# A change to a kernel

A Trainium2 kernel in raw Bass. Each change is traced through the code before it is run; then its result is given, and at the end why.

## The inputs

From the reference program:

~~~python
D_MODEL = 1024
BATCH = 1
SEQ = 512
DEPTH = 1
DEC_BATCH = 8
DEC_SEQ = 4
PAST_LEN = 2048
PAGE_SIZE = 128
SSD_HEADS = 8
SSD_HEAD_DIM = 64
SSD_INNER = SSD_HEADS * SSD_HEAD_DIM
SSD_GROUPS = 2
SSD_STATE = 128
SSD_CONV = 4
SSD_CHUNK = 128
CONV_DIM = SSD_INNER + 2 * SSD_GROUPS * SSD_STATE
ATT_HEADS = 8
ATT_HEAD_DIM = 64
ATT_INNER = ATT_HEADS * ATT_HEAD_DIM
IDX_HEADS = 8
IDX_DIM = 64
TOPK_MAX = 256
Q_BLOCK = 128
N_BUCKETS = 32
MAX_DISTANCE = 128
MEM_TOKENS = 256
MEM_HEADS = 4
MEM_HEAD_DIM = 128
MEM_INNER = MEM_HEADS * MEM_HEAD_DIM
PEER_HEADS = 8
PEER_KEYS = 128
PEER_EXPERTS = PEER_KEYS * PEER_KEYS
PEER_HALF = 128
PEER_QDIM = 2 * PEER_HALF
PEER_TOPK = 16
PEER_BLOCK = 128
MIX_WIDTH = SSD_INNER + ATT_INNER
IN_SPLITS = (SSD_INNER, CONV_DIM, SSD_HEADS, ATT_INNER, ATT_INNER, ATT_INNER, IDX_HEADS * IDX_DIM, IDX_DIM, IDX_HEADS)
IN_COLS = sum(IN_SPLITS)
ALPHA = (2.0 * DEPTH) ** 0.25
BETA = (8.0 * DEPTH) ** -0.25
LN_EPS = 1e-5
~~~

The reference program's inputs, by name, type and shape:

~~~text
x_prompt: float32 [1, 512, 1024]
mem_prompt: float32 [1, 256, 1024]
x_sample: float32 [8, 4, 1024]
cache_k: float32 [161, 128, 8, 64]
cache_v: float32 [161, 128, 8, 64]
cache_kidx: float32 [161, 128, 64]
cache_mem_k: float32 [8, 256, 4, 128]
cache_mem_v: float32 [8, 256, 4, 128]
state_ssm: float32 [8, 8, 64, 128]
state_conv: float32 [8, 3, 1024]
page_table: int32 [8, 16]
w_in: float32 [1024, 3664]
conv_w: float32 [4, 1024]
conv_b: float32 [1024]
dt_bias: float32 [8]
a_log: float32 [8]
d_skip: float32 [8]
ssd_norm_w: float32 [512]
rel_bias: float32 [32, 8]
w_out: float32 [1024, 1024]
ln1_g: float32 [1024]
ln1_b: float32 [1024]
w_cq: float32 [1024, 512]
w_ck: float32 [1024, 512]
w_cv: float32 [1024, 512]
w_co: float32 [512, 1024]
ln2_g: float32 [1024]
ln2_b: float32 [1024]
peer_wq: float32 [1024, 2048]
peer_subkeys: float32 [8, 2, 128, 128]
peer_u: float32 [16384, 1024]
peer_v: float32 [16384, 1024]
ln3_g: float32 [1024]
ln3_b: float32 [1024]
~~~

## The kernel

This version passes the check below. Parts that the changes do not touch are left out, as marked.

~~~python
import itertools
from contextlib import ExitStack
import numpy as np
import concourse.bass as bass
from concourse import mybir
F32 = mybir.dt.float32
F32R = mybir.dt.float32r
I32 = mybir.dt.int32
U32 = mybir.dt.uint32
ALU = mybir.AluOpType
ACT = mybir.ActivationFunctionType
AX_X = mybir.AxisListType.X
P = 128
D = 1024
KD = D // P
SEQ, NB, TS = 512, 8, 4
NS = NB * TS
NT = SEQ + NS
HALF = NT // 2
NTILE = SEQ // P + 1
STILE = NTILE - 1
H, HD = 8, 64
CONV = 1024
NPAGE, PAGE = 16, 128
PAST = NPAGE * PAGE
NKEY = PAST + NS
NBUCKET = 32
KV_RING, KV_STEP = 12, 256
MH, MD, MEM = 4, 128, 256
# ... lines 30 to 38 left out
S_KI, S_DT, S_WI, NSMALL = 0, 64, 72, 80
# ... lines 40 to 44 left out
PART = 512 + NS
# ... lines 46 to 62 left out
    def __call__(self, ins, sem=None):
        sem = self.own if sem is None else sem
        self.count_up(ins, sem)
        self.eng.wait_ge(sem, self.count[id(sem)])
class Ctx:
    def __init__(self, nc, A):
        self.nc, self.A = nc, A
        self.stack, self.sems = ExitStack(), []
        self.psum = self.stack.enter_context(nc.psum_tensor("psum", [P, 8, 512], F32))
        self.bank = [self.psum[:, i] for i in range(8)]
    def pair(self, i):
        return self.psum[:, 2 * i:2 * i + 2, 0:HALF]
    def keep(self, stack, name, shape, side="left"):
        return stack.enter_context(self.nc.sbuf_tensor(name, shape, F32, side=side))
    def sem(self, name, software_dma=False):
        s = self.nc.alloc_semaphore(name)
        if not software_dma:
            self.sems.append(s)
        return s
# ... lines 82 to 104 left out
    V, nk, last = c.nc.vector, (t + 1) * P, min(256, SEQ // 4) // 8
# ... lines 106 to 119 left out
def load_unit(c, eng, n):
# ... lines 121 to 124 left out
    for j in range(pages):
        at = (g * (NB // 2) + b) * NPAGE + q * pages + j
        page = eng.value_load(c.ptab[0:1, at:at + 1], min_val=0, max_val=src.shape[0] - 1)
        eng.dma_start(kv_slot(c, n)[:, j * 512:(j + 1) * 512],
                      src[bass.ds(page, 1)].rearrange("a p n -> p (a n)")).then_inc(c.kv_in[n % KV_RING], 16)
# ... lines 130 to 132 left out
        half = slice(HD * (b % 2), HD * (b % 2) + HD)
# ... lines 134 to 136 left out
def stage_front(c):
    nc, A, bank = c.nc, c.A, c.bank
    RING = 3
    NROWS = (NB + 1) * (TS + 3)
    with ExitStack() as es:
        def sb(name, shape, dt=F32):
            return es.enter_context(nc.sbuf_tensor(name, shape, dt))
# ... lines 144 to 183 left out
        NKC, HB, HT = PAST // 512, NB // 2, H * TS
# ... lines 185 to 198 left out
        x_in = [c.sem(f"x_in{k}") for k in range(KD)]
# ... lines 200 to 226 left out
        at = {name: g for g, name in enumerate(slots)}
# ... lines 228 to 232 left out
        with nc.Block() as block:
            @block.sync
            def _(sp):
# ... lines 236 to 245 left out
                for k in range(KD):
                    sp.dma_start(xT[:, k], A["xT"][:, k]).then_inc(x_in[k], 16)
# ... lines 248 to 286 left out
                sp.wait_ge(ix["idx_mm"], 2 * (NKC + 1))
# ... lines 288 to 298 left out
                sp.wait_ge(c.ki_in, 16 * KIDX_SP * NPAGE)
                sp.wait_ge(s["store"], 32)
            @block.tensor
            def _(pe):
# ... lines 303 to 315 left out
                def small():
                    dst = [take(("small", q)) for q in range(2)]
                    pe.wait_ge(f["wsmall_in"], 16)
                    for k in range(KD):
                        pe.wait_ge(x_in[k], 16)
# ... lines 321 to 325 left out
                def small_rows():
                    dst = take(("smallrow",))
                    pe.wait_ge(f["emptied"], at[("small", 1)] + 1)
# ... lines 329 to 388 left out
                def turn(t):
# ... lines 390 to 395 left out
                    ins.then_inc(s["tr_mm"], 1)
# ... lines 397 to 443 left out
                def new_states():
# ... lines 445 to 448 left out
                    pe.wait_ge(s["xdd_ready"], NTILE)
# ... lines 450 to 469 left out
                def sample_index():
                    pe.wait_ge(ix["q_ready"], 1)
                    pe.wait_ge(c.ki_in, 16 * KIDX_SP * NPAGE)
                    pe.wait_ge(c.ki_in_pool, 16 * (NB - KIDX_SP) * NPAGE)
# ... lines 474 to 488 left out
                    pe.wait_ge(s["ynT_ev"], NTILE)
# ... lines 490 to 494 left out
                def sample_sums():
                    pe.wait_ge(ix["w_ready"], 1)
                    pe.wait_ge(ix["relu"], 2 * (NKC + 1))
# ... lines 498 to 576 left out
            def _(act):
# ... lines 578 to 663 left out
                def sample_past():
                    act.wait_ge(f["bias_st"], 16)
                    act.wait_ge(ix["sel_mm"], 1)
                    nc.scalar.activation(c.scores[:, 0:512], bank[4][:], ACT.Copy).then_inc(ix["past"], 1)
# ... lines 668 to 723 left out
                act.wait_ge(s["yn_ready"], NTILE)
# ... lines 725 to 743 left out
            def _(dve):
# ... lines 745 to 800 left out
                for t in range(NTILE):
# ... lines 802 to 806 left out
                    dve.wait_ge(s["tr_mm"], t + 1)
# ... lines 808 to 872 left out
                def accumulate(t):
                    nk, sc = (t + 1) * P, score[t]
                    link(V.tensor_scalar(wi, c.small[:, t, S_WI:S_WI + H], H ** -0.5, None, ALU.mult))
# ... lines 876 to 886 left out
                def sample_queries():
# ... lines 888 to 890 left out
                    for half in range(2):
                        for i in range(2):
                            lo = HD * i
                            src = (c.qiT[:, :, SEQ:NT] if i == half else c.swapped[:])[lo:lo + HD]
# ... lines 895 to 898 left out
                    link(V.tensor_tensor(wx, c.small[0:NS, STILE, S_WI:S_WI + H].unsqueeze(2)
                                         .to_broadcast([NS, H, TS]),
                                         t_sel[0:NS].unsqueeze(1).to_broadcast([NS, H, TS]), ALU.mult), ix["wx"])
                def sample_weights():
# ... lines 903 to 907 left out
                    link(V.memset(c.scores[:, 512:PART], NOT_CAUSAL))
                def sample_list():
                    dve.wait_ge(ix["sel_mm"], 1)
                    new = c.scores[P - NS:P, 512:PART]
# ... lines 912 to 914 left out
                    link(V.tensor_copy(c.left, c.scores[:, 0:PART]))
# ... lines 916 to 929 left out
            def _(pool):
# ... lines 931 to 944 left out
                pool.dma_start(A["kidx_p"].rearrange("(t p) n -> p t n", p=P),
                               c.small[:, 0:STILE, S_KI:S_KI + HD]).then_inc(store, 16)
                pool.dma_start(A["kidx_s"], c.small[0:NS, STILE, S_KI:S_KI + HD]).then_inc(store, 16)
                pool.wait_ge(c.pt_in, 16)
                pool.wait_ge(f["filled"], at[("z", 4)] + 1)
                load_kidx(c, pool, 2 * NPAGE, 4 * NPAGE, c.ki_in_pool)
# ... lines 951 to 953 left out
                load_kidx(c, pool, 4 * NPAGE, 6 * NPAGE, c.ki_in_pool)
# ... lines 955 to 957 left out
                for lo in (0, HD):
                    pool.dma_start(c.swapped[lo:lo + HD], c.qiT[HD - lo:P - lo, :, SEQ:NT]).then_inc(c.swap_in, 16)
                for j in range(5):
# ... lines 961 to 966 left out
                    if j == 0:
                        pool.wait_ge(ix["idx_mm"], 2 * (NKC + 1))
                        for n in range(5, KV_RING, 2):
# ... lines 970 to 979 left out
                pool.wait_ge(c.ki_in_pool, 16 * (NB - KIDX_SP) * NPAGE)
def stage_attention(c):
    nc, A, bank = c.nc, c.A, c.bank
    NTP = SEQ // P
    BW = 2 * P
    HT, HB = H * TS, NB // 2
    NKC = PAST // 512
    KS = KV_STEP
    NST = PAST // KS
    UP = KS // PAGE
    NP_NEW = NKC * 512
    stop_k = SAMPLE_K
    with ExitStack() as es:
        def sb(name, shape, dt=F32):
            return es.enter_context(nc.sbuf_tensor(name, shape, dt))
        T = sb("Tbias", [P, H, BW])
# ... lines 996 to 1002 stand in the diff
        scS, wk, vals = c.scores[:, 0:PART], c.left, c.vals
        mskS, eqS, preS = sb("mskS", [P, PART]), sb("eqS", [P, PART]), sb("prefixS", [P, PART])
        thr, Tb = sb("thr", [NS, 1]), sb("thr_all", [P, 1])
# ... lines 1006 to 1011 left out
        trow, oh, omask, tsum = (k_of[n] for n in ("t_rows", "bucket_keys", "out_mask", "t_sum"))
        same, earlier = k_of["same_token"], k_of["earlier_part"]
        relbS = sb("relbS", [TS * NBUCKET, H])
# ... lines 1015 to 1021 stand in the diff
                      for lo, hi in ((0, 6), (6, 10), (10, 14)))
# ... lines 1023 to 1031 stand in the diff
        def arrived(n):
            return c.kv_in[n % KV_RING], 16 * UP * (n // KV_RING + 1)
        def unit(kind, i, b):
            return (kind * 2 * NST + i) * HB + b
        def used(i):
            return (z["log_mm"], i + 1 + i // NST) if i < 2 * NST else (v_used, i - 2 * NST + 1)
        def load_units(eng, parity, first, end):
            for n in range(first + parity, end, 2):
                eng.wait_ge(*used((n - KV_RING) // HB))
                load_unit(c, eng, n)
        NU = 4 * NST * HB
        with nc.Block() as block:
            @block.sync
            def _(sp):
                sp.dma_start(packed[:], A["att_const"]).then_inc(z["c_in"], 16)
# ... lines 1047 to 1053 stand in the diff
            @block.tensor
            def _(pe):
                def qk(t, h):
                    n, half, nk = t * H + h, slice(HD * (h % 2), HD * (h % 2) + HD), (t + 1) * P
# ... lines 1058 to 1061 left out
                def attend(t, between):
                    def turn(h):
                        n = t * H + h
                        pe.wait_ge(s["exp"], n + 1)
                        if n >= 2:
                            pe.wait_ge(s["pt"], n - 1)
# ... lines 1068 to 1070 left out
                        ins.then_inc(s["tr_mm"], 1)
                    def pv(h):
                        pe.wait_ge(s["pt"], t * H + h + 1)
# ... lines 1074 to 1076 left out
                        ins.then_inc(s["pv_mm"], 1)
                    if t:
# ... lines 1079 to 1083 left out
                        pe.wait_ge(z["masked"], NKC + 1)
# ... lines 1085 to 1094 left out
                def turn_out(t):
                    pe.wait_ge(s["att"], t + 1)
                    pe.wait_ge(s["pt"], (t + 1) * H)
# ... lines 1098 to 1104 left out
                def k_step(i):
                    g, q = i // NST, i % NST
                    m = g * (NST + 1) + q
# ... lines 1108 to 1111 left out
                    near = q - (NST - 2)
# ... lines 1113 to 1117 left out
                    for k in range(4):
                        for b in range(HB):
                            kk = slot(unit(0, i, b)).rearrange("p (j k n) -> p k j n", j=UP, k=4)
# ... lines 1121 to 1124 left out
                    if q == NST - 1:
                        m += 1
                        pe.wait_ge(z["logit"], m - 1)
                        nc.tensor.matmul(bank[5 + m % 2][:, 0:NS], RB[:].rearrange("k b h t -> k (b h t)"),
                                         oh[:, 512:PART], start=True, stop=False)
                        for k in range(4):
                            ins = nc.tensor.matmul(bank[5 + m % 2][:, 0:NS],
                                                   Q[:, g, k].rearrange("p b h t -> p (b h t)"), c.kT[:, k, SEQ:NT],
# ... lines 1133 to 1139 left out
                def sample_masks(g):
                    pe.wait_ge(z["mask"], 1)
                    pe.wait_ge(z["logit"], (g + 1) * (NST + 1))
                    if g == 0:
                        pe.wait_ge(s["pt"], H)
                    else:
                        pe.wait_ge(z["pt"], 5)
                    for q in range(NKC + 1):
                        n, part = g * (NKC + 1) + q, min(q, NKC - 1)
                        if n >= 2:
                            pe.wait_ge(z["masked"], n - (q > 0))
                        w, at = (512, 0) if q < NKC else (NS, 512)
# ... lines 1152 to 1156 left out
                def sample_turn(g):
                    pe.wait_ge(z["exp"], g + 1)
                    pe.wait_ge(z["masked"], (g + 1) * (NKC + 1))
                    pe.wait_ge(z["logit"], 2 * (NST + 1))
                    for q in range(5):
                        if 5 * g + q >= 2:
                            pe.wait_ge(z["pt"], 5 * g + q - 1)
                        for k in range(4 * q, min(4 * q + 4, NPAGE + 1)):
                            m = P if k < NPAGE else NS
                            ins = nc.tensor.transpose(bank[5 + (5 * g + q) % 2][0:m, (k % 4) * P:(k % 4 + 1) * P],
                                                      LS[:, g, k * P:k * P + m], c.ident[:])
                        ins.then_inc(z["tr_mm"], 1)
                def v_step(i):
# ... lines 1170 to 1175 stand in the diff
                        for b in range(HB):
# ... lines 1177 to 1187 stand in the diff
                        ins = nc.tensor.matmul(bank[5 + 2 * g][:, k * HB * TS:(k + 1) * HB * TS], Om[:, g, k * P:(k + 1) * P], tsum[:],
                                               start=True, stop=True)
                    ins.then_inc(z["ot_mm"], 1)
                far_bias()
# ... lines 1192 to 1213 left out
                for i in range(12, 2 * NST):
# ... lines 1215 to 1217 left out
            def _(act):
                def attend(t, between={}):
                    nk = (t + 1) * P
                    def exp(h):
                        n = t * H + h
                        act.wait_ge(s["logit"], n + 1)
                        if n >= 2:
                            act.wait_ge(s["tr_mm"], n - 1)
                        nc.scalar.activation(E[:, h % 2, 0:nk], L[:, h % 2, 0:nk], ACT.Exp, scale=-1.0,
                                             bias=mx[:, t % 2, h:h + 1],
                                             accum_out=den[:, t % 2, h:h + 1]).then_inc(s["exp"], 1)
                    def spread(h):
                        n = t * H + h
                        act.wait_ge(s["tr_mm"], n + 1)
                        if n >= 2:
                            act.wait_ge(s["pv_mm"], n - 1)
                        nc.scalar.activation(PT[:, h % 2, 0:t + 1], bank[2 + h % 2][:, 0:nk].rearrange(
                            "p (k q) -> p k q", q=P), ACT.Copy).then_inc(s["pt"], 1)
                    if t >= 2:
                        act.wait_ge(s["att"], t - 1)
                    for pair in range(4):
                        exp(2 * pair)
                        exp(2 * pair + 1)
# ... lines 1241 to 1251 left out
                def logits(i):
                    g, q = i // NST, i % NST
                    m = g * (NST + 1) + q
                    act.wait_ge(z["log_mm"], m + 1)
                    dst = LS[:, g, q * KS:(q + 1) * KS]
                    if q < NST - 2:
# ... lines 1258 to 1261 left out
                    if q == NST - 1:
                        m += 1
                        act.wait_ge(z["log_mm"], m + 1)
                        nc.scalar.activation(LS[:, g, PAST:NKEY], bank[5 + m % 2][:, 0:NS],
                                             ACT.Copy).then_inc(z["logit"], 1)
                def sample_exp(g):
                    act.wait_ge(z["max"], g + 1)
                    nc.scalar.activation(LS[:, g], LS[:, g], ACT.Exp, scale=-1.0, bias=ngm[:, g:g + 1],
# ... lines 1270 to 1276 stand in the diff
                        if q < 4:
                            nc.scalar.activation(PTS[:, 4 * q:4 * q + 4],
                                                 bank[5 + n % 2][:].rearrange("p (k r) -> p k r", k=4),
                                                 ACT.Copy).then_inc(z["pt"], 1)
                        else:
                            nc.scalar.activation(PTS[0:NS, NPAGE], bank[5 + n % 2][0:NS, 0:P],
                                                 ACT.Copy).then_inc(z["pt"], 1)
                def sample_out(g):
                    act.wait_ge(z["ot_mm"], g + 1)
                    at = SEQ + HB * TS * g
                    nc.scalar.activation(c.mixedT[:, 4:8, at:at + HB * TS],
                                         bank[5 + 2 * g][:, 0:4 * HB * TS]
                                         .rearrange("p (k r) -> p k r", k=4), ACT.Copy).then_inc(z["ot"], 1)
# ... lines 1290 to 1307 left out
            def _(dve):
                V = nc.vector
                link = Link(dve, d_own)
                def sample_setup():
# ... lines 1312 to 1316 left out
                    for g in range(2):
                        at = SEQ + g * HB * TS
# ... lines 1319 to 1327 left out
                def last_rounds(first, end):
                    pick_rounds(c, link, c.sc_last[:], STILE - 1, first, end)
                def attend(t, after={}):
                    nk = (t + 1) * P
                    far = max(0, nk - BW)
                    for h in range(H):
                        n = t * H + h
                        dve.wait_ge(s["qk_mm"], n + 1)
                        if n >= 2:
                            dve.wait_ge(s["exp"], n - 1)
# ... lines 1338 to 1344 left out
                        link(V.tensor_tensor_reduce(out=by_tile(l[:, 0:nk]), in0=by_tile(l[:, 0:nk]),
                                                    in1=mask_of(c, t), scale=-1.0, scalar=3e38, op0=ALU.add,
                                                    op1=ALU.min, accum_out=mx[:, t % 2, h:h + 1]), s["logit"])
# ... lines 1348 to 1350 left out
                def scale_out(t):
                    dve.wait_ge(s["exp"], (t + 1) * H)
                    link(V.reciprocal(rden[:], den[:, t % 2]))
                    dve.wait_ge(s["pv_mm"], (t + 1) * H)
                    if t:
                        dve.wait_ge(s["attT_mm"], t)
                    link(V.tensor_tensor(o[:].rearrange("p (h d) -> p h d", h=H),
                                         bank[4][:].rearrange("p (h d) -> p h d", h=H),
                                         rden[:].unsqueeze(2).to_broadcast([P, H, HD]), ALU.mult), s["att"])
                def sample_threshold():
# ... lines 1361 to 1375 left out
                    for i, op in enumerate((ALU.is_gt, ALU.is_equal)):
# ... lines 1377 to 1379 left out
                    link(V.tensor_tensor_scan(preS[:], c.ones[:, 0:1].to_broadcast([P, PART]), eqS[:], 0.0,
# ... lines 1381 to 1388 left out
                def mask_logits(g):
                    for q in range(NKC + 1):
                        n = g * (NKC + 1) + q
                        dve.wait_ge(z["mask_mm"], n + 1)
                        w = 512 if q < NKC else NS
                        part = LS[:, g, q * 512:q * 512 + w]
                        link(V.tensor_tensor_reduce(out=part, in0=part, in1=bank[((7, 3), (6, 5))[g][q % 2]][:, 0:w], scale=-1.0,
                                                    scalar=3e38, op0=ALU.add, op1=ALU.min,
                                                    accum_out=low5[:, g, q:q + 1]), z["masked"])
                    link(V.tensor_reduce(ngm[:, g:g + 1], low5[:, g], AX_X, ALU.min), z["max"])
# ... lines 1399 to 1405 stand in the diff
                    sample_rounds(c, link, first, end)
                F = ROUNDS_IN_FRONT
                rounds(F, F + 2)
                sample_setup()
# ... lines 1410 to 1424 left out
def layer_norm(c, link, r, mv, n, gb, out, pre, sqrt_done, count, done):
    V = c.nc.vector
    for q in range(2):
        link(V.bn_stats(mv[0:n, 6 * q:6 * q + 6], r[0:n, q * 512:(q + 1) * 512]))
    link(V.bn_aggr(mv[0:n, 12:14], mv[0:n, 0:12]))
    link(V.tensor_scalar(mv[0:n, 14:15], mv[0:n, 13:14], EPS, None, ALU.add), pre)
    link.eng.wait_ge(sqrt_done, count)
# ... lines 1432 to 1437 stand in the diff
    nc, A, bank = c.nc, c.A, c.bank
    mkT, mv_ = c.mkT, c.mv
    last = NTILE - 1
    with ExitStack() as es:
        def sb(name, shape, dt=F32):
            return es.enter_context(nc.sbuf_tensor(name, shape, dt))
        w = c.G[:].rearrange("p (k n) -> p k n", k=KD)
        x = sb("x_rows", [P, 2, D])
        wcq = sb("w_cq", [P, KD, 512])
        wco = sb("w_co", [P, MH, D])
        mkS = w.rearrange("p b (h m) -> p b h m", h=MH)
        spare = c.mixedT[:].rearrange("p k n -> p (k n)")[:, 0:4 * D].rearrange("p (b m n) -> p b m n", b=4, m=2)
# ... lines 1450 to 1452 left out
        PS, oS, rdenS = sb("pT_sample", [P, 2, 2, P]), sb("o_sample", [P, 512]), sb("rden_sample", [P, 1])
# ... lines 1454 to 1459 left out
        mx, den, rden = sb("mx_m", [P, 2, MH]), sb("den_m", [P, 2, MH]), sb("rden_m", [P, MH])
        r1, r2 = sb("resid1", [P, D]), sb("resid2", [P, D])
        st1, st2 = sb("mv1", [P, 16]), sb("mv2", [P, 16])
        gb1, gb2 = sb("ln1", [P, 2, D]), sb("ln2", [P, 2, D])
        names = ("gb", "wcq", "wco", "mix", "res1", "pre1", "sqrt1", "h1", "q_mm", "q_ev", "qm", "log_mm", "max", "exp",
# ... lines 1465 to 1471 stand in the diff
            return bank[6 + h // 2][0:rows(i), (h % 2) * MEM:(h % 2 + 1) * MEM]
        with nc.Block() as block:
            @block.sync
            def _(sp):
# ... lines 1476 to 1482 stand in the diff
                sp.dma_start(wcq[:], A["w_cq"]).then_inc(s["wcq"], 16)
                rows_in(1)
                sp.dma_start(wco[:], A["w_co"]).then_inc(s["wco"], 16)
                sp.dma_start(msum[:], A["mem_sum"]).then_inc(s["sum_in"], 16)
                sp.dma_start(gb2[:], A["ln2"].to_broadcast([P, 2, D])).then_inc(s["gb"], 16)
                for i in range(2, NTILE):
                    sp.wait_ge(s["res1"], i - 1)
                    rows_in(i)
                sp.wait_ge(s["mix"], NTILE)
# ... lines 1492 to 1495 left out
                sp.wait_ge(s["q_mm"], NTILE)
                for b in range(4, NB):
                    sp.dma_start(mvS[b], A["cmv"][b].rearrange("(k p) n -> p k n", p=P)).then_inc(s["mv_rest"], 16)
                sp.wait_ge(s["log_mm"], NTILE)
# ... lines 1500 to 1502 left out
            def _(pe):
                used = itertools.count()
                def mix(i):
                    if i == 1:
                        pe.wait_ge(s["res1"], 1)
                    if i >= 2:
                        pe.wait_ge(s["q_ev"], i - 1)
# ... lines 1510 to 1520 stand in the diff
                                                   start=first, stop=end)
                    ins.then_inc(s["mix" if i < last else "mix_mm"], 1)
                def fold_mix():
# ... lines 1524 to 1527 left out
                def transpose_h(i, done):
# ... lines 1529 to 1535 left out
                    ins.then_inc(s["tr_mm"], 1)
                    return k0 + 1
                def queries(i, transposed):
# ... lines 1539 to 1544 left out
                    pe.wait_ge(s["res1"], min(i + 2, NTILE))
# ... lines 1546 to 1550 left out
                def queries_sample(transposed):
                    pe.wait_ge(s["tr"], transposed)
                    pe.wait_ge(s["q_ev"], last)
                    for k in range(KD):
                        ins = nc.tensor.matmul(bank[1][k % 4 * NS:(k % 4 + 1) * NS, :], c.hT[:, k, SEQ:NT], wcq[:, k],
# ... lines 1556 to 1562 left out
                def early_scores(j):
# ... lines 1564 to 1566 left out
                    else:
                        pe.wait_ge(s["res2"], NTILE)
# ... lines 1569 to 1571 left out
                def logits(i):
                    if i < last:
                        pe.wait_ge(s["q_ev"], i + 1)
                    if i:
                        pe.wait_ge(s["pt"], i)
# ... lines 1577 to 1598 left out
                def transpose_sample():
                    pe.wait_ge(s["exp"], NTILE)
# ... lines 1601 to 1604 left out
                def outs_sample():
                    pe.wait_ge(s["pt"], NTILE)
# ... lines 1607 to 1623 left out
                def outs(i):
                    n = rows(i)
                    pe.wait_ge(s["pt"], i + 1)
                    pe.wait_ge(s["res1"], min(i + 3, NTILE))
# ... lines 1628 to 1634 left out
                def back(i):
# ... lines 1636 to 1641 left out
                    for half in range(2):
                        for h in range(MH):
                            dst, first, end = (bank[2 + half], h == 0, h == MH - 1) if i < last else (
# ... lines 1645 to 1689 left out
            def _(act):
# ... lines 1691 to 1698 left out
                def store_hT(i):
                    n = rows(i)
                    act.wait_ge(s["tr_mm"], next(used))
# ... lines 1702 to 1712 left out
                def exps(i):
# ... lines 1714 to 1717 left out
                    if i == last:
                        nc.scalar.activation(Pm[:, i % 2, 0], bank[6][:, 0:MEM], ACT.Exp, bias=mx[:, i % 2, 0:1],
                                             scale=SCALE, accum_out=den[:, i % 2, 0:1]).then_inc(s["exp"], 1)
                        return
                    for h in range(MH):
                        if (i, h) == (last - 1, MH // 2):
                            act.wait_ge(s["q_mm"], NTILE)
# ... lines 1725 to 1728 left out
                    ins.then_inc(s["exp"], 1)
                def weights(i):
# ... lines 1731 to 1737 left out
                    ins.then_inc(s["pt"], 1)
# ... lines 1739 to 1750 left out
                def weights_sample():
                    act.wait_ge(s["zero"], 1)
                    act.wait_ge(s["trp_mm"], NTILE)
# ... lines 1754 to 1757 left out
                    ins.then_inc(s["pt"], 1)
                def outs_sample():
                    act.wait_ge(s["rden"], 1)
                    act.wait_ge(s["o_mm"], NTILE)
                    nc.scalar.activation(oS[:], bank[0][:], ACT.Copy, scale=rdenS[:, 0:1]).then_inc(s["oS"], 1)
# ... lines 1763 to 1805 left out
            def _(dve):
                V = nc.vector
                link = Link(dve, d_own)
                def norm1(i):
                    n = rows(i)
                    dve.wait_ge(x_in[i % 2], 16 * (i // 2 + 1))
# ... lines 1812 to 1834 left out
                def probs(i):
                    n, Pt = rows(i), Pm[:, i % 2]
                    dve.wait_ge(s["exp"], i + 1)
# ... lines 1838 to 1862 left out
                dve.wait_ge(s["log_mm"], NTILE)
                link(V.reduce_max(mx[:, last % 2, 0:1], bank[6][:, 0:MEM], AX_X))
                link(V.tensor_scalar(mx[:, last % 2, 0:1], mx[:, last % 2, 0:1], -SCALE, None, ALU.mult), s["max"])
                dve.wait_ge(s["exp"], NTILE)
# ... lines 1867 to 1920 left out
class RouteBuffers:
    def __init__(self, c, stack):
        def sb(name, shape, dt=F32):
            return stack.enter_context(c.nc.sbuf_tensor(name, shape, dt))
        self.v16, self.cand = sb("v16", [P, 2, TOPK]), sb("cand", [P, NCAND])
        self.first, self.second, self.sample = ((sb("i16_" + n, [P, k, 2, TOPK], U32), sb("gi_" + n, [P, k, TOPK], U32))
                                                for n, k in (("first", BATCH), ("second", BATCH), ("sample", 2)))
# ... lines 1928 to 1937 left out
def score_programs(c, room):
    nc, A, bank = c.nc, c.A, c.bank
# ... lines 1940 to 1970 left out
    def pe_scores(pe):
        def scores(j):
# ... lines 1973 to 1995 left out
    def act_scores(act):
        def scores(j):
# ... lines 1998 to 2020 left out
    def dve_scores(dve):
        V = nc.vector
        for k in range(KD):
            V.tensor_copy(hH[:, k], c.hT[:, k, P:SEQ]).then_inc(h_split, 1)
            dve.wait_ge(h_split, 2 * k + 1)
            V.tensor_tensor(hL[:, k], c.hT[:, k, P:SEQ], hH[:, k].bitcast(F32), ALU.subtract).then_inc(h_split, 1)
# ... lines 2027 to 2054 left out
TB = 32
# ... lines 2056 to 2097 left out
def stage_activate(c):
    nc, A, bank = c.nc, c.A, c.bank
    S, hH, hL = c.S, c.hH, c.hL
    with ExitStack() as es:
        def sb(name, shape, dt=F32):
            return es.enter_context(nc.sbuf_tensor(name, shape, dt))
# ... lines 2104 to 2111 left out
        G = c.G[:].rearrange("p (a j t) -> p a j t", a=2, t=TB)
# ... lines 2113 to 2125 left out
        def steps(columns, dot, tile_pre, gates_out, late_picks, tile_gates, slots_in, hots, unit, route, flush):
# ... lines 2127 to 2130 left out
            for p in range(STILE):
                for st in range(TSTEP):
                    nc_, nd = STEP_COLS[p][st], STEP_DOTS[p][st]
                    routed, gates, first = st == (0 if p else 5), st == (0 if p else 7), st == 0 and p > 0
# ... lines 2135 to 2419 left out
def stage_experts(c):
    nc, A, bank = c.nc, c.A, c.bank
    with ExitStack() as es:
        def sb(name, shape, dt=F32):
            return es.enter_context(nc.sbuf_tensor(name, shape, dt))
# ... lines 2425 to 2427 left out
        G, a = [c.G_group[0], G_rest[:]], [c.a_group[0], a_rest[:]]
# ... lines 2429 to 2455 left out
        with nc.Block() as block:
            @block.sync
            def _(sp):
# ... lines 2459 to 2462 left out
                def body(r, b):
# ... lines 2464 to 2476 left out
                    if r is None and b == 1:
                        sp.dma_start(gb[:], A["ln3"].to_broadcast([P, 2, D])).then_inc(fin["gb"], 16)
# ... lines 2479 to 2487 left out
                sp.wait_ge(fin["store"], 16 * NTILE)
# ... lines 2489 to 2547 left out
            def _(dve):
# ... lines 2549 to 2560 left out
                def product(r, b, j):
# ... lines 2562 to 2565 left out
                    V.tensor_tensor(wf[:, j % 2].rearrange("p (b t) -> p b t", b=NTB),
                                    a[p][:, j].rearrange("p (b t) -> p b t", b=NTB),
                                    G[p].rearrange("p (b j t) -> p b j t", b=NTB, j=GS)[:, :, j],
# ... lines 2569 to 2582 left out
                def body(r, b):
                    g, p = at(r, 2, b), b % 2
                    first = r is None and b == 0
                    for j in range(GS):
# ... lines 2587 to 2589 left out
                        elif not first:
                            split(r, b - 1, GS - 1)
                        if first and j == GS - 1:
                            gather_weights()
                        if j == (GS - 1 if first else 0):
# ... lines 2595 to 2597 left out
                        if not first:
                            add(r, b, j)
                    for s in range(0 if first else GS, GR):
# ... lines 2601 to 2614 left out
                for i, t in enumerate(FINAL):
# ... lines 2616 to 2634 left out
            def _(pe):
                pe.sem_inc(v_mm, GS)
                def products(n, j, t):
                    for q in range(2):
                        for m, (w, x) in enumerate(((wH, vH), (wL, vH), (wH, vL))):
# ... lines 2640 to 2669 left out
def build(nc, A, upto=99, dump=None):
    c = Ctx(nc, A)
    with c.stack, ExitStack() as right:
        c.ident = c.keep(c.stack, "ident", [P, P])
        c.iota = c.keep(c.stack, "iota", [P, P])
        c.tri = c.keep(c.stack, "tri", [P, P])
        c.low = c.keep(c.stack, "low", [P, P])
        c.lowneg = c.keep(c.stack, "lowneg", [P, P])
        c.ones = c.keep(c.stack, "ones", [P, P])
        c.triS = c.keep(c.stack, "triS", [NS, NS])
        c.lowS = c.keep(c.stack, "lowS", [NS, NS])
        c.lowSneg = c.keep(c.stack, "lowSneg", [NS, NS])
        c.onesS = c.keep(c.stack, "onesS", [NS, NS])
        c.bsel = c.keep(c.stack, "bsel", [NS, NB])
        c.bcol = c.keep(c.stack, "bcol", [P, NB, NS])
        c.vecs = c.keep(c.stack, "vecs", [P, NVEC])
        c.fold = c.keep(c.stack, "fold", [P, NS])
        c.const = {"ident": c.ident, "iota": c.iota, "tri": c.tri, "low": c.low, "lowneg": c.lowneg, "ones": c.ones, "triS": c.triS, "lowS": c.lowS, "lowSneg": c.lowSneg, "onesS": c.onesS, "bsel": c.bsel, "bcol": c.bcol}
        memory = ExitStack()
        c.stack.enter_context(memory)
        c.mkT, c.mv = c.keep(memory, "mkT", [P, MH, MEM]), c.keep(memory, "mv_rows", [P, 2, 512])
        with ExitStack() as mid:
            c.mixedT = c.keep(mid, "mixedT", [P, KD, NT])
            with ExitStack() as att:
                c.qT = c.keep(att, "qT", [P, 4, NT])
                c.kqT = c.keep(att, "kqT", [P, 8, NT])
                c.kT, c.qiT = c.kqT[:, 0:4], c.kqT[:, 4:8]
                c.kiT = c.keep(att, "kiT", [P, NT])
                c.v = c.keep(att, "v", [P, NTILE, 512])
                c.small = c.keep(att, "small", [P, NTILE, NSMALL])
                c.pt_in, c.ki_in = c.sem("page_table_in"), c.sem("ki_in")
                c.ki_in_pool = c.sem("ki_in_pool", True)
                c.swap_in, c.ki_twice = c.sem("qi_swap_in", True), c.sem("ki_twice", True)
                c.swapped = c.keep(att, "qi_swapped", [P, 4, NS])
                c.bias_rows = nc.dram_tensor("bias_rows", [P, H * 3 * P], F32, kind="Internal").ap()
                c.ptab = att.enter_context(nc.sbuf_tensor("ptab", [1, NB * NPAGE], I32))
                c.sc_last = c.keep(att, "scores_last", [P, SEQ])
                c.max8 = c.keep(att, "max8", [P, 8])
                c.scores = c.keep(att, "scores_sample", [P, 6 * P])
                listed = c.qiT.rearrange("p k n -> p (k n)")
                c.left, c.vals = listed[:, 0:PART], listed[:, PART:PART + SAMPLE_K]
                c.room = c.keep(att, "room", [P, KD * (SEQ + 3) + KD * (NB + 1) * (TS + 3)])
                c.kidx = c.keep(att, "kidx", [P, NB // 2, PAST], "right")
                c.kv_first = c.room[:, 0:4 * 1024].rearrange("p (s n) -> p s n", s=4)
# ... lines 2714 to 2727 stand in the diff
        memory.close()
        c.res0, c.resS = c.keep(c.stack, "res_first", [P, 3, PH * TOPK]), c.keep(c.stack, "res_sample", [P, 3, 2 * TOPK])
        c.ids, c.dot = c.stack.enter_context(nc.sbuf_tensor("gather_ids", [P, NG, GR], U32)), c.keep(c.stack, "dots", [P, NG, GR])
        c.ids_ready, c.dot_done, c.h_rep = c.sem("ids_ready"), c.sem("dot_done"), c.sem("h_rep")
        if dump and upto <= 6:
            return dump(c)
        c.S = c.keep(c.stack, "S", [P, STILE - 1, 2 * PH * NKEYS])
        c.acts = c.keep(c.stack, "acts", [P, RA, ND])
        c.G_group, c.a_group = [c.S[:, 0, 0:GCOL]], [c.S[:, 1, 0:GCOL].rearrange("p (j t) -> p j t", j=GS)]
        c.v_raw = [c.S[:, 2, j * D:(j + 1) * D] for j in range(2)]
# ... lines 2738 to 2740 left out
        with ExitStack() as routed:
            c.route = RouteBuffers(c, routed)
            c.hH = routed.enter_context(nc.sbuf_tensor("hH", [P, KD, ND], F32R))
            c.hL = routed.enter_context(nc.sbuf_tensor("hL", [P, KD, ND], F32R))
            c.S0_last = c.hT[:].rearrange("p k n -> p (k n)")[:, KD * NT - 2 * NKEYS:KD * NT]
            c.ug = c.keep(routed, "u_gather", [P, RG, D])
            c.ug_in = [c.sem(f"ug_in{i}", True) for i in range(RG)]
            c.u = c.keep(routed, "u_raw", [P, RAW, KD, P])
            c.uH, c.uL = (routed.enter_context(nc.sbuf_tensor(n, [P, RU, KD, P], F32R)) for n in ("uH", "uL"))
            stage_activate(c)
        hTs.close()
        stage_experts(c)
def shape_constants():
# ... lines 2754 to 2780 left out
    near = np.arange(PAST - 512, PAST)
    k["bucket_keys"] = onehot(np.concatenate([PAST + t - near[None, :], t - (np.arange(NS) % TS)[None, :]], 1)
                              ).transpose(1, 0, 2).reshape(TS * NBUCKET, 512 + NS)
    k["t_rows"] = (np.arange(TS * NBUCKET)[:, None] // NBUCKET == np.arange(TS)[None, :]).astype(f)
    half = NB // 2
# ... lines 2786 to 2806 left out
def layouts(x):
# ... lines 2808 to 2810 left out
    w_in = x["w_in"]
    cut = lambda at, n: w_in[:, at:at + n]
    wt = np.concatenate([cut(OFF_XBC, CONV), cut(OFF_Q, 512), cut(OFF_K, 512), cut(OFF_QI, 512)], 1)
    xr = np.concatenate([x["x_prompt"].reshape(SEQ, D), x["x_sample"].reshape(NS, D)], 0)
    vec = {n: x[n].reshape(-1) for n in VEC if n != "bias_far"}
    vec["bias_far"] = x["rel_bias"][NBUCKET - 1]
    out = {
# ... lines 2818 to 2838 left out
        "w_out": chunks(x["w_out"]),
# ... lines 2840 to 2846 left out
        "u_rows": x["peer_u"].reshape(NKEYS, NKEYS, D).transpose(1, 0, 2),
        "v_rows": x["peer_v"].reshape(NKEYS, NKEYS, D).transpose(1, 0, 2),
# ... lines 2849 to 2862 left out
def kernel(**inputs):
# ... lines 2864 to 2866 left out
    arrays, A = {}, {}
    for name, a in layouts({k: np.asarray(v) for k, v in inputs.items()}).items():
        arrays[f"in_{name}"] = a
        A[name] = nc.dram_tensor(f"in_{name}", a.shape, mybir.dt.from_np(a.dtype), kind="ExternalInput").ap()
    for name, shape in OUTPUTS.items():
        A[name] = nc.dram_tensor(f"out_{name}", shape, F32, kind="ExternalOutput").ap()
    A["gates"] = nc.dram_tensor("gate_table", [NG, P, GCOL], F32, kind="Internal").ap()
# ... lines 2874 to 2877 left out
~~~

## The check

Each version is built for the chip and then run in the instruction-level simulator with its race detector on. The run must end, and the outputs must be finite and agree with the reference within bounds. A version can fail by a data race, a semaphore race, a deadlock, NaN or inf, wrong values, a read of memory that it has not written, or a refusal by the build. The simulator fills memory that was never written with NaN and refuses most reads of bytes that still belong to an earlier tile.

## Change 1, to the kernel above

~~~diff
--- before.py
+++ after.py
@@ -996,7 +996,9 @@
         L = sb("logits", [P, 2, SEQ])
         E = sb("probs", [P, 2, SEQ])
         PT = sb("probsT", [P, 2, NTP, P])
-        mx, den, rden = sb("mx", [P, 2, H]), sb("den", [P, 2, H]), sb("rden", [P, H])
+        spare_col = c.scores[:, PART:]
+        mx, den = (spare_col[:, at:at + 2 * H].rearrange("p (i h) -> p i h", i=2) for at in (0, 2 * H))
+        rden = spare_col[:, 4 * H:5 * H]
         o = sb("att", [P, 512])
         LS = sb("logitsS", [P, 2, NKEY])
         farb = sb("far_bias", [P, 1])
@@ -1015,7 +1017,8 @@
         RB = sb("RB", [TS * NBUCKET, HB, H, TS])
         Q = sb("Qblk", [P, 2, 4, HB, H, TS])
         PTS = sb("PTS", [P, NPAGE + 1, P])
-        low5, ngm, denS, rdenS = sb("mxS", [P, 2, NKC + 1]), *(sb(n, [P, 2]) for n in ("ngm", "denS", "rdenS"))
+        low5 = spare_col[:, 5 * H:5 * H + 2 * (NKC + 1)].rearrange("p (g q) -> p g q", g=2)
+        ngm, denS, rdenS = (spare_col[:, at:at + 2] for at in range(7 * H, 7 * H + 6, 2))
         Om = sb("OmS", [P, 2, 512])
         spare = PTS[0:NS].rearrange("p k n -> p (k n)").rearrange("p (m n) -> p m n", n=P)
         vs, Ma, Mb = (spare[:, lo:hi].rearrange("p a n -> p (a n)").rearrange("p (i n) -> p i n", n=stop_k)
@@ -1023,9 +1026,10 @@
         names = ("T_in", "qk_mm", "logit", "exp", "tr_mm", "pt", "pv_mm", "att", "attT_mm", "attT")
         s = {n: c.sem("dsap_" + n) for n in names}
         names = ("c_in", "rb", "far_mm", "cnt", "lim_mm", "mask", "qblk", "log_mm", "logit", "mask_mm",
-                 "masked", "max", "exp", "tr_mm", "pt", "pv_mm", "om", "ot_mm", "ot")
+                 "masked", "max", "exp", "tr_mm", "pt", "om", "ot_mm", "ot")
         z = {n: c.sem("dsas_" + n) for n in names}
         v_used = c.sem("v_used")
+        first_w = c.w_first[:].rearrange("p (k n) -> p k n", n=D)
         d_own = c.sem("att_dve")
         def slot(n):
             return kv_slot(c, n)
@@ -1047,7 +1051,12 @@
                 sp.dma_start(relbS[:], A["rel_bias_rows"]).then_inc(z["c_in"], 16)
                 skew = bass.AP(c.bias_rows.tensor, P - 1, [[H * 3 * P - 1, P], [3 * P, H], [1, BW]])
                 sp.dma_start(T[:], skew).then_inc(s["T_in"], 16)
+                for k in W_FIRST:
+                    sp.dma_start(first_w[:, k - W_FIRST[0]], A["w_out"][:, k]).then_inc(c.w_in[k], 16)
                 load_units(sp, 0, KV_RING, NU)
+                sp.wait_ge(v_used, 2 * NST)
+                for k in W_SECOND:
+                    sp.dma_start(c.kv_rest[:, k - W_SECOND[0]], A["w_out"][:, k]).then_inc(c.w_in[k], 16)
             @block.gpsimd
             def _(pool):
                 load_units(pool, 1, KV_RING, NU)
@@ -1170,6 +1179,8 @@
                     g, q = i // NST, i % NST
                     if q == 0:
                         pe.wait_ge(z["pt"], 5 * (g + 1))
+                    if q == NST - 1:
+                        nc.tensor.matmul(bank[7 - g][:], PTS[0:NS, NPAGE], c.v[0:NS, STILE], start=False, stop=False)
                     for b in range(HB):
                         pe.wait_ge(*arrived(unit(1, i, b)))
                     for j in range(UP):
@@ -1177,11 +1188,8 @@
                             ins = nc.tensor.matmul(bank[7 - g][b * HT:(b + 1) * HT, :],
                                                    PTS[:, q * UP + j, b * HT:(b + 1) * HT],
                                                    slot(unit(1, i, b))[:, j * 512:(j + 1) * 512],
-                                                   start=q == 0 and j == 0, stop=False)
+                                                   start=q == 0 and j == 0, stop=q == NST - 1 and j == UP - 1)
                     ins.then_inc(v_used, 1)
-                    if q == NST - 1:
-                        nc.tensor.matmul(bank[7 - g][:], PTS[0:NS, NPAGE], c.v[0:NS, STILE],
-                                         start=False, stop=True).then_inc(z["pv_mm"], 1)
                 def sample_out(g):
                     pe.wait_ge(z["om"], g + 1)
                     for k in range(4):
@@ -1270,7 +1278,7 @@
                                          accum_out=denS[:, g:g + 1]).then_inc(z["exp"], 1)
                 def sample_turn(g):
                     if g:
-                        act.wait_ge(z["pv_mm"], g)
+                        act.wait_ge(v_used, NST * g)
                     for q in range(5):
                         n = 5 * g + q
                         act.wait_ge(z["tr_mm"], n + 1)
@@ -1399,7 +1407,7 @@
                 def sample_out(g):
                     dve.wait_ge(z["exp"], g + 1)
                     link(V.reciprocal(rdenS[:, g:g + 1], denS[:, g:g + 1]))
-                    dve.wait_ge(z["pv_mm"], g + 1)
+                    dve.wait_ge(v_used, NST * (g + 1))
                     link(V.scalar_tensor_tensor(Om[:, g], bank[7 - g][:], rdenS[:, g:g + 1], omask,
                                                 ALU.mult, ALU.mult), z["om"])
                 def rounds(first, end):
@@ -1432,6 +1440,8 @@
     link(V.reciprocal(mv[0:n, 15:16], mv[0:n, 14:15]))
     link(V.scalar_tensor_tensor(r[0:n, :], r[0:n, :], mv[0:n, 12:13], gb[0:n, 0], ALU.subtract, ALU.mult))
     link(V.scalar_tensor_tensor(out[0:n, :], r[0:n, :], mv[0:n, 15:16], gb[0:n, 1], ALU.mult, ALU.add), done)
+W_FIRST, W_SECOND = range(2, 5), range(5, 8)
+W_ORDER = (*W_FIRST, *W_SECOND, 0, 1)
 WQ_RING = 3
 EARLY_Q = 2
 def stage_mix_memory(c):
@@ -1465,7 +1475,7 @@
                  "prob", "trp_mm", "pt", "o_mm", "oT", "co_mm", "res2", "pre2", "sqrt2", "h2", "tr_mm", "tr", "mk_in",
                  "mv_in", "mv_rest", "sum_in", "zero", "rden", "oS", "fold_mm", "qrow", "qT", "mix_mm", "mix_part", "co_part_mm", "co_part")
         s = {n: c.sem("mm_" + n) for n in names}
-        x_in, w_in = [c.sem(f"x_rows_in{i}") for i in range(2)], [c.sem(f"w_out_in{k}") for k in range(KD)]
+        x_in, w_in = [c.sem(f"x_rows_in{i}") for i in range(2)], c.w_in
         d_own = c.sem("mm_dve")
         SCALE = MD ** -0.5
         def logit_bank(i, h):
@@ -1476,7 +1486,7 @@
                 def rows_in(i):
                     src = A["x_rows"][i * P:(i + 1) * P] if i < last else A["x_rows"][SEQ:NT]
                     sp.dma_start(x[0:rows(i), i % 2], src).then_inc(x_in[i % 2], 16)
-                for k in range(KD):
+                for k in range(W_FIRST[0]):
                     sp.dma_start(w[:, k], A["w_out"][:, k]).then_inc(w_in[k], 16)
                 rows_in(0)
                 sp.dma_start(gb1[:], A["ln1"].to_broadcast([P, 2, D])).then_inc(s["gb"], 16)
@@ -1510,11 +1520,11 @@
                     if i >= 3:
                         pe.wait_ge(s["oT"], i - 2)
                     for half in range(2):
-                        for k in range(KD):
+                        for at, k in enumerate(W_ORDER if i < last else range(KD)):
                             if i == 0 and half == 0:
                                 pe.wait_ge(w_in[k], 16)
                             if i < last:
-                                dst, first, end = bank[half], k == 0, k == KD - 1
+                                dst, first, end = bank[half], at == 0, at == KD - 1
                             else:
                                 dst, first, end = bank[half][k % 4 * NS:(k % 4 + 1) * NS], k < 4, k >= 4
                             ins = nc.tensor.matmul(dst, c.mixedT[:, k, cols(i)], w[:, k, half * 512:(half + 1) * 512],
@@ -2714,14 +2724,16 @@
                 c.kv_rest = c.kidx[:].rearrange("p r n -> p (r n)").rearrange("p (s n) -> p s n", s=KV_RING - 4)
                 c.kv_in = [c.sem(f"kv_in{i}", i % 2 == 1) for i in range(KV_RING)]
                 stage_front(c)
+                c.w_in = [c.sem(f"w_out_in{k}", True) for k in range(KD)]
+                c.w_first = c.keep(att, "w_out_first", [P, len(W_FIRST) * D], "right")
                 stage_attention(c)
             if dump and upto <= 4:
                 return dump(c)
             c.reset_semaphores()
             c.h = c.keep(right, "h", [P, NTILE, D], "right")
             hTs = right.enter_context(ExitStack())
+            c.G = c.keep(hTs, "Gtile", [P, KD * D], "right")
             c.hT = c.keep(hTs, "hT", [P, KD, NT], "right")
-            c.G = c.keep(hTs, "Gtile", [P, KD * D], "right")
             c.wq = c.G[:, 0:WQ_RING * KD * P].rearrange("p (i k n) -> p i k n", i=WQ_RING, k=KD)
             c.wq_in = [c.sem(f"wq_in{i}") for i in range(WQ_RING)]
             stage_mix_memory(c)
~~~

### Trace

1. The hunks, in order.
- `mx`, `den`, `rden` become views of `c.scores[:, PART:]`.
- `low5`, `ngm`, `denS`, `rdenS` become views of the same columns.
- `z["pv_mm"]` is dropped; `first_w` views the new `c.w_first` as [P, 3, 1024].
- SP in `stage_attention` loads `w_out` chunks 2..4 into `first_w`, and after `v_used >= 2 * NST` chunks 5..7 into `c.kv_rest[:, 0..2]`, each on `c.w_in[k]`.
- `v_step`: the new-key matmul into `bank[7 - g]` moves to the head of step `q == NST - 1`; `stop` moves to the `j == UP - 1` matmuls.
- ACT `sample_turn` and DVE `sample_out` wait on `v_used`.
- `W_FIRST`, `W_SECOND`, `W_ORDER` are new; `stage_mix_memory` uses `c.w_in`, loads only k = 0, 1 into `w`, and sums k in `W_ORDER`.
- `build`: `c.w_in` semaphores with `software_dma=True`, `c.w_first` on the right side, `c.G` allocated before `c.hT`.

2. Spare columns. PART = 544, `c.scores` has 6·128 = 768 columns, so 224 are spare. Relative offsets: `mx` 0..15, `den` 16..31, `rden` 32..39, `low5` 40..49 (NKC + 1 = 5, twice), `ngm` 56..57, `denS` 58..59, `rdenS` 60..61. They are disjoint and inside. The printed accesses to `c.scores` (`[:, 0:512]`, `[:, 512:PART]`, `[:, 0:PART]`) end at column 543. Each statistic is written first by `accum_out`, `tensor_reduce` or `reciprocal` under the same waits as before. All are fp32 SBUF operands starting at partition 0. Other uses of `c.scores` in omitted lines cannot be seen.

3. Accumulation in `bank[7 - g]`. NST = 2048/256 = 8, UP = 2, HB = 4, HT = 32. At q = 0, j = 0 four matmuls with `start=True` write quadrants 0..3. The Trainium skill, PSUM — Partial Sum Buffer, states that a first matmul clears bits only on the quadrants it writes, so the four groups are independent. At q = 7 the moved matmul adds with `start=False` onto bits set by steps 0..6, then j = 0, 1 add, and j = 1 stops each quadrant. The sum holds the same terms. Its operand `PTS[0:NS, NPAGE]` is covered by `pe.wait_ge(z["pt"], 5 * (g + 1))` at q = 0.

4. The new waits. `v_used` rises once per step: 8 after g = 0, 16 after g = 1. Does 8 cover the moved matmul? It is issued before the matmul that carries increment 8, and the Trainium skill, TensorE: Matmul & The Clock Gate, states that matmuls finish in program order. ACT `sample_turn(1)` waits `NST * 1` = 8 before it rewrites `PTS`; DVE `sample_out` waits 8 and 16 before it reads `bank[7]`, `bank[6]`. Both counts are reached and both orders hold.

5. SP and the ring. NU = 4·8·4 = 128. The last SP unit is n = 126: `used((126 - 12) // 4 = 28)` gives `(v_used, 13)`. Then `sp.wait_ge(v_used, 16)`; PE reaches 16 after units 124..127 arrive, and all are issued before that wait (125, 127 by Pool). No cycle forms. `c.kv_rest` is [P, 8, 1024] (4·2048/8), and slots 0..2 take chunks of 1024 columns. At `v_used` = 16 PE has passed the `arrived` wait of every V unit and finished its last matmul, so earlier loads into and reads of those slots are over. `kv_slot` is left out; the wait covers any mapping. The `first_w` loads go to a fresh tensor with no other user in this stage.

6. Semaphores across the stage boundary. `c.sem(..., True)` keeps `w_in` out of `self.sems`; the body of `reset_semaphores` is left out. Each `w_in[k]` gets exactly one +16: k = 2..7 in `stage_attention`, k = 0, 1 in `stage_mix_memory`. `pe.wait_ge(w_in[k], 16)` at i = 0, half = 0 runs over all eight k in `W_ORDER`, so every wait has one increment that meets it, and each read of a chunk follows its load.

7. Where the chunks land. The design needs `c.G` to fall on the bytes of `kidx` and `w_first`. Right-side sizes per partition: `kidx` 4·2048·4 = 32768 B, `w_first` 3·1024·4 = 12288 B, `h` 5·1024·4 = 20480 B, `G` 32768 B, `hT` 8·544·4 = 17408 B. With the side filled downward from a top T: `kidx` is [T−32768, T), `w_first` [T−45056, T−32768). After `att` closes: `h` is [T−20480, T), `G` [T−53248, T−20480). Chunk k of `w` starts at T−53248 + 4096k: k = 2 gives T−45056, the start of `w_first`; k = 5 gives T−32768, the start of `kidx`, which is `kv_rest[:, 0]`; k = 7 ends at T−20480. The addresses agree, and `h` covers only `kv_rest` slots 3..7. The allocator is not printed; the exact fit supports the downward reading.

8. Who writes `w[:, 2..7]` under the name `Gtile`? `w = c.G[:].rearrange("p (k n) -> p k n", k=KD)`, and `c.G = c.keep(hTs, "Gtile", ...)` is a new tensor, made after `att` has freed `w_out_first` and `kidx`. The only printed writes before the mix are `for k in range(W_FIRST[0]): sp.dma_start(w[:, k], ...)`, k = 0, 1. First trip of `mix`: i = 0, half = 0, at = 0, k = 2. PE passes `w_in[2] >= 16` and issues `nc.tensor.matmul(dst, c.mixedT[:, k, cols(i)], w[:, k, half * 512:(half + 1) * 512], ...)`. Those bytes were last written through `first_w`, that is as `w_out_first`. At at = 3..5 the bytes of k = 5..7 were last written as `kidx`. The other users of `c.G` (such as `mkS`, `c.wq`) belong to later work; the SP loads after `sp.wait_ge(s["mix"], NTILE)` follow the mix. The simulator refuses most reads of bytes that still belong to an earlier tile, and this matmul's read is one that it refuses, on every schedule, even though the values are the right ones.

9. Remaining places. For i < last, `first, end` follow `at`, so k = 2 starts and k = 1 stops each bank; for i = last the order stays `range(KD)`. The swap of `G` and `hT` keeps the right-side total. In `stage_attention` SBUF grows by 12288 B less the seven small statistics tensors; the total cannot be formed, since allocations at lines 1006 to 1011 and others are left out. No printed SP wait ends `stage_attention` with chunks 5..7 in flight; they target bytes of `G` only, which PE reads after `w_in`, while SP writes k = 0, 1 at [T−53248, T−45056), disjoint from them.

10. Weighing. Steps 2 to 7 close: counts, orders and addresses hold. A refusal for space cannot be shown from the printed lines. Step 8 is certain: the first matmul of `mix(0)` reads `Gtile` chunk 2, which nothing wrote under that name. The run is expected to build, pass the attention stage, and stop at that matmul with a read of memory that still holds another tensor's data.

Verdict before the run: it reads memory that it has not written, or goes out of bounds (chance of passing: 17 in 100).

### Result

The version read memory that it had not written, or went out of bounds.

~~~text
RuntimeError: Attempt to read data for sbuf tensor Gtile (id: 88) accessed memory that's potentially conflicting with
  - w_out_first (line 76, 
~~~

## Why change 1 failed

Another version passed the same check. Against the failing version (the hunks that bear on the fault; 4 others are left out):

~~~diff
--- before.py
+++ after.py
@@ -1029,7 +1026,6 @@
                  "masked", "max", "exp", "tr_mm", "pt", "om", "ot_mm", "ot")
         z = {n: c.sem("dsas_" + n) for n in names}
         v_used = c.sem("v_used")
-        first_w = c.w_first[:].rearrange("p (k n) -> p k n", n=D)
         d_own = c.sem("att_dve")
         def slot(n):
             return kv_slot(c, n)
@@ -1051,12 +1047,11 @@
                 sp.dma_start(relbS[:], A["rel_bias_rows"]).then_inc(z["c_in"], 16)
                 skew = bass.AP(c.bias_rows.tensor, P - 1, [[H * 3 * P - 1, P], [3 * P, H], [1, BW]])
                 sp.dma_start(T[:], skew).then_inc(s["T_in"], 16)
-                for k in W_FIRST:
-                    sp.dma_start(first_w[:, k - W_FIRST[0]], A["w_out"][:, k]).then_inc(c.w_in[k], 16)
                 load_units(sp, 0, KV_RING, NU)
-                sp.wait_ge(v_used, 2 * NST)
-                for k in W_SECOND:
-                    sp.dma_start(c.kv_rest[:, k - W_SECOND[0]], A["w_out"][:, k]).then_inc(c.w_in[k], 16)
+                for n, chunks_of in enumerate((W_FIRST, W_REST)):
+                    sp.wait_ge(v_used, 2 * NST - 1 + n)
+                    for k in chunks_of:
+                        sp.dma_start(c.kv_rest[:, k], A["w_out"][:, k]).then_inc(c.w_in[k], 16)
             @block.gpsimd
             def _(pool):
                 load_units(pool, 1, KV_RING, NU)
@@ -1440,8 +1435,7 @@
     link(V.reciprocal(mv[0:n, 15:16], mv[0:n, 14:15]))
     link(V.scalar_tensor_tensor(r[0:n, :], r[0:n, :], mv[0:n, 12:13], gb[0:n, 0], ALU.subtract, ALU.mult))
     link(V.scalar_tensor_tensor(out[0:n, :], r[0:n, :], mv[0:n, 15:16], gb[0:n, 1], ALU.mult, ALU.add), done)
-W_FIRST, W_SECOND = range(2, 5), range(5, 8)
-W_ORDER = (*W_FIRST, *W_SECOND, 0, 1)
+W_FIRST, W_REST = range(4, 8), range(4)
 WQ_RING = 3
 EARLY_Q = 2
 def stage_mix_memory(c):
@@ -1486,8 +1480,6 @@
                 def rows_in(i):
                     src = A["x_rows"][i * P:(i + 1) * P] if i < last else A["x_rows"][SEQ:NT]
                     sp.dma_start(x[0:rows(i), i % 2], src).then_inc(x_in[i % 2], 16)
-                for k in range(W_FIRST[0]):
-                    sp.dma_start(w[:, k], A["w_out"][:, k]).then_inc(w_in[k], 16)
                 rows_in(0)
                 sp.dma_start(gb1[:], A["ln1"].to_broadcast([P, 2, D])).then_inc(s["gb"], 16)
                 sp.dma_start(wcq[:], A["w_cq"]).then_inc(s["wcq"], 16)
@@ -2698,6 +2690,10 @@
         memory = ExitStack()
         c.stack.enter_context(memory)
         c.mkT, c.mv = c.keep(memory, "mkT", [P, MH, MEM]), c.keep(memory, "mv_rows", [P, 2, 512])
+        c.h = c.keep(right, "h", [P, NTILE, D], "right")
+        hTs = right.enter_context(ExitStack())
+        c.G = c.keep(hTs, "Gtile", [P, KD * D], "right")
+        c.w_in = [c.sem(f"w_out_in{k}", True) for k in range(KD)]
         with ExitStack() as mid:
             c.mixedT = c.keep(mid, "mixedT", [P, KD, NT])
             with ExitStack() as att:
@@ -2718,21 +2716,15 @@
                 c.scores = c.keep(att, "scores_sample", [P, 6 * P])
                 listed = c.qiT.rearrange("p k n -> p (k n)")
                 c.left, c.vals = listed[:, 0:PART], listed[:, PART:PART + SAMPLE_K]
-                c.room = c.keep(att, "room", [P, KD * (SEQ + 3) + KD * (NB + 1) * (TS + 3)])
-                c.kidx = c.keep(att, "kidx", [P, NB // 2, PAST], "right")
+                c.kidx = c.G[:].rearrange("p (r n) -> p r n", r=NB // 2)
                 c.kv_first = c.room[:, 0:4 * 1024].rearrange("p (s n) -> p s n", s=4)
-                c.kv_rest = c.kidx[:].rearrange("p r n -> p (r n)").rearrange("p (s n) -> p s n", s=KV_RING - 4)
+                c.kv_rest = c.G[:].rearrange("p (s n) -> p s n", s=KV_RING - 4)
                 c.kv_in = [c.sem(f"kv_in{i}", i % 2 == 1) for i in range(KV_RING)]
                 stage_front(c)
-                c.w_in = [c.sem(f"w_out_in{k}", True) for k in range(KD)]
-                c.w_first = c.keep(att, "w_out_first", [P, len(W_FIRST) * D], "right")
                 stage_attention(c)
             if dump and upto <= 4:
                 return dump(c)
             c.reset_semaphores()
-            c.h = c.keep(right, "h", [P, NTILE, D], "right")
-            hTs = right.enter_context(ExitStack())
-            c.G = c.keep(hTs, "Gtile", [P, KD * D], "right")
             c.hT = c.keep(hTs, "hT", [P, KD, NT], "right")
             c.wq = c.G[:, 0:WQ_RING * KD * P].rearrange("p (i k n) -> p i k n", i=WQ_RING, k=KD)
             c.wq_in = [c.sem(f"wq_in{i}") for i in range(WQ_RING)]
~~~

The message names a read of `Gtile` on bytes that belong to `w_out_first`. SP loads `w_out` chunks 2..4 by `sp.dma_start(first_w[:, k - W_FIRST[0]], ...)` into `c.w_first`, owned by `att`. After `att` closes, `c.G = c.keep(hTs, "Gtile", ...)` is allocated over those bytes, and before the mix the printed lines of `stage_mix_memory` write only `w[:, 0]` and `w[:, 1]` (`range(W_FIRST[0])`). `W_ORDER` starts at k = 2, so the reader is likely the first matmul of `mix(0)`, on `w[:, 2, 0:512]`; the message names no instruction. The rule comes from the check and the message: most reads of bytes that still belong to an earlier tensor are refused, this one among them. In the original kernel the same matmul was protected by `for k in range(KD)` loading all eight chunks into `w`.

The repair allocates `c.G` before `att`, makes `c.kidx` and `c.kv_rest` views of `c.G`, drops `c.w_first`, and loads each chunk into `c.kv_rest[:, k]`, the same bytes as `w[:, k]` (8 slots of 1024). That cures it: one live tensor holds the data, with no reliance on allocator placement.

On a chip, `pe.wait_ge(w_in[k], 16)` orders the read after the load, so no harm follows if the addresses coincide as computed; the allocator is not printed, and this is not run.

The trace in hindsight. Step 8 decided it: before the mix the printed lines write only k = 0, 1 under the name `Gtile`, and the first trip reads k = 2, last written as `w_out_first`. Step 7 rested on a guess, the downward fill; the message confirms that `Gtile` overlaps `w_out_first`, though not the exact offsets, so step 8's "the values are the right ones" stays not run. Steps 2, 5, 6 and 9 rested on left-out lines (other uses of `c.scores`, `kv_slot`, `reset_semaphores`, allocations). The result settles the space doubt: the kernel built and ran as far as a `Gtile` read. The `kidx` read at k = 5..7, named in step 8, is absent from the passing version, where `c.kidx` views `c.G`.

To carry over. When a load is moved into an earlier stage, check that the destination is the same allocated tensor (or a view of it) that the later stage reads and that it stays live across both; matching addresses of a freed tensor and a new one do not satisfy the check.
